# A change to a kernel

A Trainium2 kernel in Tile. Each change is traced through the code before it is run; then its result is given, and at the end why.

## The inputs

From the reference program:

~~~python
D_MODEL = 2048
BATCH = 1
SEQ = 512
DEPTH = 1
HEAD_DIM = 64
A_Q_HEADS = 16
A_KV_HEADS = 4
A_GROUP = A_Q_HEADS // A_KV_HEADS
WINDOW = 128
B_HEADS = 16
BLOCK = 128
D_FF = ((8 * D_MODEL // 3 + 255) // 256) * 256
EPS = 1e-6
A_Q_W = A_Q_HEADS * HEAD_DIM
A_KV_W = A_KV_HEADS * HEAD_DIM
B_W = B_HEADS * HEAD_DIM
IN_SPLITS = (A_Q_W, A_KV_W, A_KV_W, B_W, B_W, B_W, D_MODEL, D_MODEL)
IN_WIDTH = sum(IN_SPLITS)
IN_OFFSETS = tuple(int(o) for o in np.cumsum(IN_SPLITS)[:-1])
kernel_name = "hybrid_swa_sink_stickbreaking_gated"
_drawn_inputs = setup_inputs
def setup_inputs(seed: int = 0) -> dict:
    key = jax.random.key(seed)
    ks = jax.random.split(key, 12)
    f32 = jnp.float32
    def w(k, shape, fan_in):
        return jax.random.normal(k, shape, f32) * (fan_in ** -0.5)
    def gain(k, shape):
        return 1.0 + 0.02 * jax.random.normal(k, shape, f32)
    return {
        "x": jax.random.normal(ks[0], (BATCH, SEQ, D_MODEL), f32),
        "norm_mix_g": gain(ks[1], (DEPTH, D_MODEL)),
        "w_in": w(ks[2], (DEPTH, D_MODEL, IN_WIDTH), D_MODEL),
        "sink_logits": 0.5 * jax.random.normal(ks[3], (DEPTH, A_Q_HEADS), f32),
        "w_branch_a": w(ks[4], (DEPTH, A_Q_W, D_MODEL), A_Q_W),
        "w_branch_b": w(ks[5], (DEPTH, B_W, D_MODEL), B_W),
        "w_out": w(ks[6], (DEPTH, D_MODEL, D_MODEL), D_MODEL),
        "norm_ffn_g": gain(ks[7], (DEPTH, D_MODEL)),
        "w_ffn_in": w(ks[8], (DEPTH, D_MODEL, 2 * D_FF), D_MODEL),
        "w_ffn_down": w(ks[9], (DEPTH, D_FF, D_MODEL), D_FF),
        "norm_final_g": gain(ks[10], (D_MODEL,)),
    }
def setup_inputs(seed=0):
    import zlib
    import numpy as np
    out = dict(_drawn_inputs(seed))
    spreads = {}
    factors = {'norm_mix_g': 5.139, 'sink_logits': 16.011, 'norm_ffn_g': 4.046, 'norm_final_g': 8.205}
    for name, (base, spread) in spreads.items():
        noise = np.random.default_rng([zlib.crc32(name.encode()), seed]).standard_normal(out[name].shape)
        drawn = base * np.exp(spread * noise) if base else spread * noise
        out[name] = __import__('jax').numpy.asarray(drawn.astype(out[name].dtype))
    for name, factor in factors.items():
        out[name] = (out[name] * factor).astype(out[name].dtype)
    return out
~~~

## The kernel

This version passes the check below.

~~~python
from collections import deque
from contextlib import ExitStack
import concourse.bass as bass
import concourse.tile as tile
from concourse import mybir
from concourse.masks import make_identity
from concourse._compat import with_exitstack
F32 = mybir.dt.float32
F32R = mybir.dt.float32r
I32 = mybir.dt.int32
AF = mybir.ActivationFunctionType
ALU = mybir.AluOpType
AX = mybir.AxisListType
P = 128
T = 512
NT = T // P
D = 2048
KD = D // P
HD = 64
NHA = 16
NKV = 4
NHB = 16
DFF = 5632
KF = DFF // P
EPS = 1e-6
SCALE = 0.125
FAR = 3.0e38
GC = 256
O_QA = 0
O_KA = 1024
O_VA = 1280
O_QB = 1536
O_KB = 2560
O_VB = 3584
O_GA = 4608
O_GB = 6656
@with_exitstack
def kernel_body(
    ctx: ExitStack,
    tc: tile.TileContext,
    x: bass.AP,
    norm_mix_g: bass.AP,
    w_in: bass.AP,
    sink_logits: bass.AP,
    w_branch_a: bass.AP,
    w_branch_b: bass.AP,
    w_out: bass.AP,
    norm_ffn_g: bass.AP,
    w_ffn_in: bass.AP,
    w_ffn_down: bass.AP,
    norm_final_g: bass.AP,
    out: bass.AP,
):
    nc = tc.nc
    x, out = x[0], out[0]
    w_in, w_ba, w_bb, w_o = w_in[0], w_branch_a[0], w_branch_b[0], w_out[0]
    w_fi, w_fd = w_ffn_in[0], w_ffn_down[0]
    cp = ctx.enter_context(tc.tile_pool(name="cp", bufs=1))
    wp = ctx.enter_context(tc.tile_pool(name="wp", bufs=3))
    tp = ctx.enter_context(tc.tile_pool(name="tp", bufs=47))
    early = ctx.enter_context(ExitStack())
    pad = ctx.enter_context(tc.tile_pool(name="pad", bufs=1, side="right"))
    unused = pad.tile([P, 376], F32, tag="pad", name="pad")
    ep = early.enter_context(tc.tile_pool(name="ep", bufs=32, side="right"))
    ca = early.enter_context(tc.tile_pool(name="ca", bufs=1, side="right"))
    ps = ctx.enter_context(tc.tile_pool(name="ps", bufs=4, space=bass.MemoryType.PSUM))
    dp = ctx.enter_context(tc.tile_pool(name="dp", bufs=1, space=bass.MemoryType.DRAM))
    serial = [0]
    def uid(s):
        serial[0] += 1
        return f"{s}_{serial[0]}"
    def slot(s, dt=F32, w=T):
        return tp.tile([P, w], dt, tag="t", name=uid(s))
    def early_slot(s, dt=F32R):
        return ep.tile([P, T], dt, tag="e", name=uid(s))
    def early_const(s, w, dt=F32):
        return ca.tile([P, w], dt, tag=s, name=s)
    def small(s, w, dt=F32, bufs=2):
        return cp.tile([P, w], dt, tag=s, name=uid(s), bufs=bufs)
    def const(s, w, dt=F32):
        return cp.tile([P, w], dt, tag=s, name=s)
    def bank(tag):
        return ps.tile([P, T], F32, tag=tag, name=uid(tag))
    def f(ap):
        return ap.bitcast(F32)
    mm = nc.tensor.matmul
    def transpose(o, i):
        mm(o, lhsT=i, rhs=ident, is_transpose=True, start=True, stop=True)
    ident = const("ident", P)
    make_identity(nc, ident)
    nc.gpsimd.memset(unused[:, :8], 0.0)
    ones = const("ones", P)
    nc.vector.memset(ones, 1.0)
    def load_after(s, src, after):
        t = slot(s)
        nc.vector.tensor_copy(t[:, :1], after[:, :1])
        nc.sync.dma_start(out=t, in_=src)
        return t
    class Weights:
        AHEAD = 2
        def __init__(self):
            self.todo = deque()
            self.ready = deque()
        def add(self, w, k0, nk, c0, ncol):
            self.todo.append((w, k0, nk, c0, ncol))
        def split(self):
            if callable(self.todo[0][0]):
                self.ready.append(self.todo.popleft()[0]())
                return
            w, k0, nk, c0, ncol = self.todo.popleft()
            raw = wp.tile([P, 1024], F32, tag="raw", name=uid("raw"))
            n = nk * ncol
            nc.sync.dma_start(
                out=raw[:, :n].rearrange("p (k c) -> p k c", k=nk),
                in_=w[k0 * P : (k0 + nk) * P, c0 : c0 + ncol].rearrange("(k p) c -> p k c", p=P),
            )
            self.ready.append(self.parts(raw, nk, n))
        def parts(self, raw, nk=2, n=1024):
            hi = wp.tile([P, 1024], F32R, tag="whi", name=uid("whi"))
            lo = wp.tile([P, 1024], F32R, tag="wlo", name=uid("wlo"))
            self.cast = nc.scalar.copy(hi[:, :n], raw[:, :n])
            nc.vector.tensor_tensor(out=lo[:, :n], in0=raw[:, :n], in1=f(hi[:, :n]), op=ALU.subtract)
            return (
                hi[:, :n].rearrange("p (k c) -> p k c", k=nk),
                lo[:, :n].rearrange("p (k c) -> p k c", k=nk),
                nk,
            )
        def held(self, item, early):
            return callable(item) and not early and fp is None
        def fill(self):
            while self.todo and len(self.ready) <= self.AHEAD and not self.held(*self.todo[0][:2]):
                self.split()
        def next(self):
            self.fill()
            return self.ready.popleft()
    W = Weights()
    def plan_cols(w, nk, c0):
        for k in range(0, nk, 4):
            W.add(w, k, 4, c0, GC)
    def plan_rows(w, k0, nk, n):
        for k in range(0, nk, 2):
            W.add(w, k0 + k, 2, n * T, T)
    gates_at = {("a", 0): 1, ("a", 1): 1, ("a", 2): 1, ("a", 3): 1, ("b", 0): 2, ("b", 1): 2, ("b", 2): 3, ("b", 3): 5}
    order_in, ng = [O_KA, O_VA], 0
    for mixer, g in gates_at:
        order_in += [o + GC * g for o in ((O_QA,) if mixer == "a" else (O_VB, O_QB, O_KB))]
        for _ in range(gates_at[mixer, g]):
            order_in.append(O_GA + GC * ng)
            ng += 1
    assert ng == 16 and O_GB == O_GA + 8 * GC
    for k, n in ((0, 2), (2, 2), (4, 4), (8, 4), (12, 4)):
        W.add(w_in, k, n, order_in[0], GC)
    for c0 in order_in[1:]:
        plan_cols(w_in, KD, c0)
    for g in range(8):
        plan_cols(w_ba, 8, g * GC)
        plan_cols(w_bb, 8, g * GC)
    for n in range(4):
        plan_rows(w_o, 0, KD, n)
    ORDER = (("p1", "p5"), ("p6", "p3"), ("p7", "p2"), ("p4",))
    LAST_ORDER = (("p1", "p5"), ("p6", "p3"), ("p2", "p7"), ("p4",))
    def steps(nq, order):
        res = []
        for names in order:
            for i in range(nq + 2 * (len(names) - 1)):
                for e, name in reversed(list(enumerate(names))):
                    if 0 <= i - 2 * e < nq:
                        res.append((name, i - 2 * e))
        return res
    def plan_group(w, k0, nq, cols, first=False, order=ORDER):
        xt, zt, yt = [None] * nq, [None] * nq, [None] * nq
        def load(tag, j, h, c):
            if tag == "raw":
                t = wp.tile([P, 1024], F32, tag="raw", name=uid("raw"))
            else:
                t = fp.tile([P, 1024], F32, tag=tag, name=uid(tag), bufs=4)
            k = k0 + 4 * j
            nc.sync.dma_start(
                out=t.rearrange("p (k c) -> p k c", k=2),
                in_=w[k * P : (k + 4) * P, cols[c] : cols[c] + T].rearrange("(k h p) c -> h p k c", h=2, p=P)[h],
            )
            return t
        def plus(a, b):
            nc.vector.tensor_tensor(out=a, in0=a, in1=b, op=ALU.add)
        def item(name, j):
            if name == "p1":
                xt[j] = load("raw" if first and j < 2 else "wx", j, 0, 0)
            elif name == "p5":
                plus(xt[j], load("wx" if first and j else "raw", j, 0, 1))
            elif name == "p6":
                zt[j] = load("wz", j, 1, 1)
                plus(xt[j], zt[j])
            elif name == "p7":
                plus(zt[j], load("wx" if first else "raw", j, 0, 1))
            elif name == "p2":
                yt[j] = load("wz", j, 1, 0)
            elif name == "p4":
                plus(xt[j], yt[j])
            return W.parts(yt[j] if name == "p2" else zt[j] if name in ("p3", "p7") else xt[j])
        for i, (name, j) in enumerate(steps(nq, order)):
            W.todo.append((lambda name=name, j=j: item(name, j), first and i < 3))
    def product(forms, banks, first, last, chunk=None, tiles=(0, 1)):
        wh, wl, _ = chunk or W.next()
        for kk in range(2):
            a = forms[kk]
            for t in tiles:
                hi, lo = a[:, t * P : (t + 1) * P], a[:, (2 + t) * P : (3 + t) * P]
                one, end = first and kk == 0, last and kk == 1
                mm(banks[t], lhsT=hi, rhs=wh[:, kk, :], start=one, stop=False, skip_group_check=True)
                mm(banks[t], lhsT=hi, rhs=wl[:, kk, :], start=False, stop=False, skip_group_check=True)
                mm(banks[t], lhsT=lo, rhs=wh[:, kk, :], start=False, stop=end, skip_group_check=True)
        gap()
    def group(nq, forms, after, tail=False):
        u, c = [bank("mm") for _ in range(2)], None
        for name, j in steps(nq, LAST_ORDER if tail else ORDER):
            if tail and name == "p4":
                chunks = [W.next() for _ in range(nq)]
                for t in range(2):
                    for j in range(nq):
                        product([forms[2 * j + i][name] for i in range(2)], u, False, j == nq - 1, chunks[j], (t,))
                    after[name](u, (t,))
                return
            if name in ("p5", "p2") and j == 0:
                c = [bank("at") for _ in range(2)]
            to = u if name in ("p1", "p6", "p7", "p4") else c
            product([forms[2 * j + i][name] for i in range(2)], to, j == 0 and name in ("p1", "p5", "p2"), j == nq - 1)
            if j == nq - 1:
                after[name](to)
    def make_forms(e, o, new):
        H = T // 2
        a, b = slice(0, H), slice(H, T)
        tt = nc.vector.tensor_tensor
        res = {}
        def put(name, v):
            r = res[name] = new(name)
            nc.scalar.copy(r[:, a], v)
            tt(out=r[:, b], in0=v, in1=f(r[:, a]), op=ALU.subtract)
            return res
        yield put("p1", e[:, a])
        d = slot("d")
        tt(out=d[:, a], in0=e[:, b], in1=o[:, b], op=ALU.subtract)
        yield put("p5", d[:, a])
        tt(out=d[:, b], in0=d[:, a], in1=e[:, a], op=ALU.subtract)
        yield put("p6", d[:, b])
        g = slot("d")
        tt(out=g[:, a], in0=d[:, b], in1=o[:, a], op=ALU.add)
        yield put("p3", g[:, a])
        tt(out=g[:, b], in0=e[:, a], in1=e[:, b], op=ALU.subtract)
        yield put("p7", g[:, b])
        yield put("p2", o[:, a])
        yield put("p4", o[:, b])
    FORMS = ("p1", "p5", "p6", "p3", "p7", "p2", "p4")
    NPAIR = KF // 2
    DOWN_PARTS = (3, 3, 3, 2)
    for g in range(NPAIR // 2):
        plan_group(w_fi, 0, 4, (g * T, DFF + g * T), g == 0)
    k0 = 0
    for nq in DOWN_PARTS:
        for n in (0, 2):
            plan_group(w_fd, k0, nq, (n * T, (n + 1) * T), order=LAST_ORDER if k0 + 4 * nq == KF and n else ORDER)
        k0 += 4 * nq
    pieces = deque()
    step = [0]
    pace = [1.0, 0.0]
    def gap():
        step[0] += 1
        pace[1] = min(pace[1] + pace[0], 2.0)
        if pieces and pieces[0][0] <= step[0] and pace[1] >= 1.0:
            pace[1] -= 1.0
            pieces.popleft()[1]()
    def later(fn, delay=3):
        pieces.append((step[0] + delay, fn))
    def features(nk, hi, lo, banks):
        k = 0
        while k < nk:
            wh, wl, n = W.next()
            for kk in range(n):
                for m, b in enumerate(banks):
                    c = slice(m * P, (m + 1) * P)
                    mm(b, lhsT=wh[:, kk, c], rhs=hi[k], start=(k == 0), stop=False)
                    mm(b, lhsT=wh[:, kk, c], rhs=lo[k], start=False, stop=False)
                    mm(b, lhsT=wl[:, kk, c], rhs=hi[k], start=False, stop=(k == nk - 1))
                k += 1
                gap()
    def tokens(nk, hi, lo, banks):
        k = 0
        while k < nk:
            wh, wl, n = W.next()
            for kk in range(n):
                for t in range(NT):
                    o = banks[t // 2][:, (t % 2) * GC : (t % 2 + 1) * GC]
                    c = slice(t * P, (t + 1) * P)
                    first, last = k == 0 and t % 2 == 0, k == nk - 1 and t % 2 == 1
                    mm(o, lhsT=hi[k][:, c], rhs=wh[:, kk, :], start=first, stop=False)
                    mm(o, lhsT=hi[k][:, c], rhs=wl[:, kk, :], start=False, stop=False)
                    mm(o, lhsT=lo[k][:, c], rhs=wh[:, kk, :], start=False, stop=last)
                k += 1
                gap()
    def rsqrt_mean(o, ssum, w, tmp):
        v, r, q = tmp
        nc.vector.tensor_scalar(out=v, in0=ssum, scalar1=1.0 / D, scalar2=EPS, op0=ALU.mult, op1=ALU.add)
        nc.scalar.activation(out=r, in_=v, func=AF.Sqrt)
        nc.vector.reciprocal(q, r)
        nc.vector.tensor_tensor(out=r, in0=q, in1=v, op=ALU.mult)
        nc.vector.scalar_tensor_tensor(out=r, in0=r, scalar=-0.5, in1=q, op0=ALU.mult, op1=ALU.mult)
        nc.vector.scalar_tensor_tensor(out=o, in0=r, scalar=1.5, in1=q, op0=ALU.add, op1=ALU.mult)
    def along_rows(col):
        b = bank("at")
        for t in range(NT):
            diag = slot("diag", w=P)
            nc.vector.tensor_scalar(out=diag, in0=ident, scalar1=col[:, t : t + 1], scalar2=None, op0=ALU.mult)
            mm(b[:, t * P : (t + 1) * P], lhsT=ones, rhs=diag, start=True, stop=True)
        return b
    upper = []
    def split_features(b, g):
        hi, lo = early_slot("fh"), early_slot("fl")
        upper.append(nc.scalar.activation(out=hi, in_=b, func=AF.Copy, scale=g))
        nc.vector.scalar_tensor_tensor(out=lo, in0=b, scalar=g, in1=f(hi), op0=ALU.mult, op1=ALU.subtract)
        return hi, lo
    gcol = const("gcol", 2 * KD)
    grow = slot("grow", w=P)
    nc.scalar.dma_start(out=grow[:KD], in_=norm_mix_g[0].rearrange("(k p) -> k p", p=P))
    nc.scalar.dma_start(out=grow[KD : 2 * KD], in_=norm_ffn_g[0].rearrange("(k p) -> k p", p=P))
    sink = const("sink", NHA)
    nc.scalar.dma_start(out=sink, in_=sink_logits[0].partition_broadcast(P))
    XP = [(0, 256), (256, 256), (512, 512), (1024, 512), (1536, 512)]
    xs = {}
    def load_x(c):
        c0, n = XP[c]
        m = T // n
        for t in range(0, NT, m):
            s = slot("x").rearrange("p (t c) -> p t c", t=m)
            nc.sync.dma_start(
                out=s, in_=x[t * P : (t + m) * P, c0 : c0 + n].rearrange("(t p) c -> p t c", p=P)
            )
            for j in range(m):
                xs[c, t + j] = s[:, j]
    load_x(0)
    W.split()
    load_x(1)
    gb = bank("at")
    mm(gb[:, : 2 * KD], lhsT=grow[: 2 * KD], rhs=ident[: 2 * KD, : 2 * KD], is_transpose=True, start=True, stop=True)
    nc.vector.tensor_copy(gcol, gb[:, : 2 * KD])
    hh, hl = [None] * KD, [None] * KD
    ss = const("ss", NT * len(XP))
    def load_h(k):
        c = max(i for i, (c0, n) in enumerate(XP) if c0 <= k * P)
        j = k - XP[c][0] // P
        b = bank("at")
        for t in range(NT):
            transpose(b[:, t * P : (t + 1) * P], xs[c, t][:, j * P : (j + 1) * P])
        hh[k], hl[k] = split_features(b, gcol[:, k : k + 1])
    def squares(c):
        for t in range(NT):
            j = len(XP) * t + c
            nc.scalar.activation(out=xs[c, t], in_=xs[c, t], func=AF.Square, accum_out=ss[:, j : j + 1])
    kb = [bank("mm") for _ in range(2)]
    load_h(0)
    W.split()
    load_x(2)
    load_h(1)
    for c in range(len(XP)):
        if c + 3 < len(XP):
            load_x(c + 3)
        wh, wl, nk = W.next()
        for kk in range(nk):
            k = XP[c][0] // P + kk
            if k + 2 < KD:
                load_h(k + 2)
            for m in range(2):
                cc = slice(m * P, (m + 1) * P)
                mm(kb[m], lhsT=wh[:, kk, cc], rhs=hh[k], start=(k == 0), stop=False)
                mm(kb[m], lhsT=wh[:, kk, cc], rhs=hl[k], start=False, stop=False)
                mm(kb[m], lhsT=wl[:, kk, cc], rhs=hh[k], start=False, stop=(k == KD - 1))
    for c in range(len(XP)):
        with tc.issue_after(upper[min(KD - 1, XP[c][0] // P + 6)].ins):
            squares(c)
    dist = []
    for b, base in enumerate((0, P)):
        df = early_const(f"dist{b}", 2 * P)
        di = df.bitcast(I32)
        nc.gpsimd.iota(di, pattern=[[-1, 2 * P]], base=base, channel_multiplier=1)
        nc.vector.tensor_copy(df, di)
        nc.gpsimd.affine_select(
            out=df, in_=df, pattern=[[-1, 2 * P]], compare_op=ALU.is_ge, fill=FAR, base=base, channel_multiplier=1
        )
        nc.gpsimd.affine_select(
            out=df, in_=df, pattern=[[1, 2 * P]], compare_op=ALU.is_gt, fill=FAR, base=P - base, channel_multiplier=-1
        )
        dist.append(df)
    ssum = const("ssum", NT)
    nc.vector.tensor_reduce(out=ssum, in_=ss.rearrange("p (t c) -> p t c", t=NT), axis=AX.X, op=ALU.add)
    inv_tok = const("inv_tok", NT)
    rsqrt_mean(inv_tok, ssum, NT, [small(s, NT) for s in ("rv", "rr", "rq")])
    ib = along_rows(inv_tok)
    inv_bc, invq_bc = early_const("inv_bc", T), early_const("invq_bc", T)
    nc.scalar.copy(inv_bc, ib)
    nc.scalar.activation(out=invq_bc, in_=ib, func=AF.Copy, scale=SCALE)
    LOW, HIGH = slice(0, HD), slice(HD, P)
    def scaled(b, by):
        v = slot("v")
        nc.vector.tensor_tensor(out=v, in0=b, in1=by, op=ALU.mult)
        return v
    def split_q(b):
        v = scaled(b, invq_bc)
        res = []
        for me, other in ((LOW, HIGH), (HIGH, LOW)):
            s = slot("q", F32R)
            nc.scalar.copy(s[me], v[me])
            nc.vector.tensor_tensor(out=s[other], in0=v[me], in1=f(s[me]), op=ALU.subtract)
            res.append(s)
        return res
    def split_k(b):
        v = scaled(b, inv_bc)
        res, low = [], []
        for me, other in ((LOW, HIGH), (HIGH, LOW)):
            s, r = slot("kh", F32R), slot("kl", F32R)
            nc.scalar.copy(s[me], v[me])
            nc.scalar.copy(s[other], v[me])
            nc.vector.tensor_tensor(out=r[me], in0=v[me], in1=f(s[me]), op=ALU.subtract)
            nc.vector.tensor_tensor(out=r[other], in0=v[me], in1=f(s[me]), op=ALU.subtract)
            res.append(s)
            low.append(r)
        return res, low
    def split_v(banks):
        res = []
        for t in range(NT):
            b = banks[t // 2][:, (t % 2) * GC : (t % 2 + 1) * GC]
            b3 = b.rearrange("p (h e) -> p h e", e=HD)
            s = slot("vv", F32R)
            s3 = s.rearrange("p (h e) -> p h e", e=P)
            inv = inv_tok[:, t : t + 1]
            nc.scalar.activation(out=s3[:, :, :HD], in_=b3, func=AF.Copy, scale=inv)
            nc.vector.scalar_tensor_tensor(
                out=s3[:, :, HD:], in0=b3, scalar=inv, in1=f(s3[:, :, :HD]), op0=ALU.mult, op1=ALU.subtract
            )
            res.append(s)
        return res
    def halves_to(o, b, tmp, cols):
        nc.vector.tensor_tensor(out=o, in0=b[LOW, cols], in1=tmp[LOW, cols], op=ALU.add)
    gate_d = [dp.tile([P, T], F32, tag=f"gate{m}", name=f"gate{m}") for m in range(2 * KD)]
    gate_no = [0]
    def gates(n):
        for _ in range(n):
            g = gate_no[0]
            gate_no[0] += 1
            if g == 15:
                split_mixed(gate_tile[0])
            gbk = [bank("mm") for _ in range(2)]
            features(KD, hh, hl, gbk)
            for m in range(2):
                v = scaled(gbk[m], inv_bc)
                nc.scalar.dma_start(out=gate_d[2 * g + m], in_=v)
            gate_tile[0] = v
    gate_tile = [None]
    yh, yl = [None] * 16, [None] * 16
    def split_mixed(v):
        assert not pieces
        rows = [load_after("yr", y_d[k], v) for k in range(5)]
        for k in range(16):
            if k + 5 < 16:
                rows.append(load_after("yr", y_d[k + 5], v))
            yh[k], yl[k] = slot("yh", F32R), slot("yl", F32R)
            nc.scalar.copy(yh[k], rows[k])
            nc.vector.tensor_tensor(out=yl[k], in0=rows[k], in1=f(yh[k]), op=ALU.subtract)
    y_d = [dp.tile([P, T], F32, tag=f"y{k}", name=f"y{k}") for k in range(16)]
    kah, kal = [], []
    for m in range(2):
        v = scaled(kb[m], inv_bc)
        for me, other in ((LOW, HIGH), (HIGH, LOW)):
            a, b = slot("kah", F32R), slot("kal", F32R)
            nc.scalar.copy(a[me], v[me])
            nc.scalar.copy(a[other], v[me])
            nc.vector.tensor_tensor(out=b[me], in0=v[me], in1=f(a[me]), op=ALU.subtract)
            nc.vector.tensor_tensor(out=b[other], in0=v[me], in1=f(a[me]), op=ALU.subtract)
            kah.append(a)
            kal.append(b)
    vbanks = [bank("mm") for _ in range(2)]
    tokens(KD, hh, hl, vbanks)
    va = split_v(vbanks)
    Q = P // 4
    def unblock(z, n, share):
        t = slot("turned")
        z4 = z[:, : n * P].rearrange("p (n c q) -> p n c q", n=n, c=4)
        t4 = t[:, : n * P].rearrange("p (n r q) -> p n r q", n=n, r=4)
        for i in range(16):
            r, c = i // 4, i % 4
            copy = nc.scalar.copy if (i + 1) * share // 16 > i * share // 16 else nc.vector.tensor_copy
            if i % 4 == n % 4:
                copy = nc.gpsimd.tensor_copy
            copy(t4[c * Q : (c + 1) * Q, :, r], z4[r * Q : (r + 1) * Q, :, c])
        return t
    def split_turned(z, n, hi, lo, share):
        t = unblock(z, n, share)[:, : n * P]
        nc.scalar.copy(hi, t)
        nc.vector.tensor_tensor(out=lo, in0=t, in1=f(hi), op=ALU.subtract)
    def unit_a(g, i, q, y):
        st = {}
        k0 = max(0, i - 1) * P
        tiles = [i] if i == 0 else [i - 1, i]
        def scores():
            s = [slot("s"), slot("s")]
            mx, nm, rs, es = [small(n, 4, bufs=3) for n in ("mx", "nm", "rs", "es")]
            for j in range(2):
                b = bank("at")
                for h in range(2):
                    o = b[:, h * 2 * P : (h + 1) * 2 * P]
                    qs = q[2 * j + h][:, i * P : (i + 1) * P]
                    mm(o, lhsT=qs, rhs=kah[g][:, k0 : k0 + 2 * P], start=True, stop=False)
                    mm(o, lhsT=qs, rhs=kal[g][:, k0 : k0 + 2 * P], start=False, stop=True)
                for h in range(2):
                    o = slice(h * 2 * P, (h + 1) * 2 * P)
                    slope = 2.0 ** (-8.0 * (4 * g + 2 * j + h + 1) / NHA)
                    nc.vector.scalar_tensor_tensor(
                        out=s[j][:, o], in0=dist[min(i, 1)], scalar=-slope, in1=b[:, o], op0=ALU.mult, op1=ALU.add
                    )
                nc.vector.tensor_reduce(
                    out=mx[:, 2 * j : 2 * j + 2], in_=s[j].rearrange("p (h k) -> p h k", h=2), axis=AX.X, op=ALU.max
                )
            sk = sink[:, 4 * g : 4 * g + 4]
            nc.vector.tensor_tensor(out=mx, in0=mx, in1=sk, op=ALU.max)
            nc.vector.tensor_scalar(out=nm, in0=mx, scalar1=-1.0, scalar2=None, op0=ALU.mult)
            nc.vector.tensor_tensor(out=es, in0=sk, in1=mx, op=ALU.subtract)
            nc.scalar.activation(out=es, in_=es, func=AF.Exp)
            for h in range(4):
                o = s[h // 2][:, (h % 2) * 2 * P : (h % 2 + 1) * 2 * P]
                nc.scalar.activation(
                    out=o, in_=o, func=AF.Exp, bias=nm[:, h : h + 1], accum_out=rs[:, h : h + 1]
                )
            nc.vector.tensor_tensor(out=rs, in0=rs, in1=es, op=ALU.add)
            nc.vector.reciprocal(es, rs)
            for h in range(4):
                o = s[h // 2][:, (h % 2) * 2 * P : (h % 2 + 1) * 2 * P]
                nc.vector.tensor_scalar(out=o, in0=o, scalar1=es[:, h : h + 1], scalar2=None, op0=ALU.mult)
            st["s"] = s
        def turn(j):
            z = slot("z")
            for m in range(2):
                a = st["s"][m].rearrange("p (h k) -> p h k", h=2)[:, :, j * P : (j + 1) * P]
                nc.vector.transpose(z[:, m * 2 * P : (m + 1) * 2 * P].rearrange("p (h k) -> p h k", h=2), a)
            ph, pl = slot("ph", F32R), slot("pl", F32R)
            split_turned(z, NT, ph, pl, 10)
            st["p", j] = (ph, pl)
        def values():
            b = bank("at")
            n = len(tiles)
            for j, t in enumerate(tiles):
                vv = va[t][:, g * P : (g + 1) * P]
                ph, pl = st["p", j]
                mm(b, lhsT=vv, rhs=ph, start=(j == 0), stop=False)
                mm(b, lhsT=vv, rhs=pl, start=False, stop=(j == n - 1))
            tmp = slot("tmp")
            nc.scalar.copy(tmp[LOW], b[HIGH])
            for h in range(4):
                halves_to(y[h // 2][(LOW, HIGH)[h % 2], i * P : (i + 1) * P], b, tmp, slice(h * P, (h + 1) * P))
            if i == NT - 1:
                for j in range(2):
                    nc.scalar.dma_start(out=y_d[2 * g + j], in_=y[j])
        return scores, [lambda j=j: turn(j) for j in range(len(tiles))], values
    history = []
    def push_a(unit):
        history.append(unit)
        n = len(history) - 1
        if unit is not None:
            later(unit[0])
        if n >= 2 and history[n - 2] is not None:
            for fn in history[n - 2][1]:
                later(fn)
        if n >= 3 and history[n - 3] is not None:
            later(history[n - 3][2])
    for g in range(4):
        qb = [bank("mm") for _ in range(2)]
        features(KD, hh, hl, qb)
        q = split_q(qb[0]) + split_q(qb[1])
        y = [None, None]
        def lazy(g=g, q=q, y=y):
            for i in range(NT):
                u = unit_a(g, i, q, y)
                if i == 0:
                    first = u[2]
                    def start(first=first, y=y):
                        y[0], y[1] = slot("ya"), slot("ya")
                        first()
                    u = (u[0], u[1], start)
                push_a(u)
        lazy()
        pace[0] = 0.36
        gates(gates_at["a", g])
    for _ in range(3):
        push_a(None)
    def strictly_before(ap, fill):
        nc.gpsimd.affine_select(
            out=ap, in_=ap, pattern=[[-1, P]], compare_op=ALU.is_gt, fill=fill, base=0, channel_multiplier=1
        )
    zero = slot("zero", w=P)
    nc.gpsimd.memset(zero, 0.0)
    corner = [[early_const(f"corner{e}{j}", 2 * P, F32R) for j in range(2)] for e in range(2)]
    for pair in corner:
        for c in pair:
            nc.vector.tensor_copy(c[:, :P], zero)
    def head_b(h, q, kh, kl, v, y):
        st = {}
        def scores(i):
            n = (i + 1) * P
            w = max(n, 2 * P)
            b = bank("at")
            qs = q[:, i * P : (i + 1) * P]
            mm(b[:, :w], lhsT=qs, rhs=kh[:, :w], start=True, stop=False)
            mm(b[:, :w], lhsT=qs, rhs=kl[:, :w], start=False, stop=True)
            if i == 3:
                a = slot("a")[:, :n]
            elif i == 2:
                st["a02"] = slot("a")
                a = st["a02"][:, P:]
            elif i == 1:
                a = slot("a")[:, :n]
            else:
                a = st["a02"][:, :P]
            fl = slot("fl")[:, :n]
            nc.scalar.activation(out=fl, in_=b[:, :n], func=AF.Sigmoid, scale=-1.0)
            strictly_before(fl[:, n - P :], 1.0)
            nc.scalar.activation(out=a, in_=b[:, :n], func=AF.Sigmoid)
            strictly_before(a[:, n - P :], 0.0)
            nc.vector.tensor_tensor_scan(fl[:, ::-1], fl[:, ::-1], fl[:, ::-1], 1.0, ALU.mult, ALU.bypass)
            nc.vector.tensor_tensor(out=a[:, : n - 1], in0=a[:, : n - 1], in1=fl[:, 1:n], op=ALU.mult)
            st["a", i] = a
        def turn(j):
            w = (NT - j) * P
            z = slot("z")
            for i in range(j, NT):
                nc.vector.transpose(z[:, (i - j) * P : (i - j + 1) * P], st["a", i][:, j * P : (j + 1) * P])
            if j == NT - 1:
                th, tl = corner[h % 2]
                oh, ol = th[:, P:], tl[:, P:]
            else:
                th, tl = slot("ath", F32R)[:, :w], slot("atl", F32R)[:, :w]
                oh, ol = th, tl
            split_turned(z, NT - j, oh, ol, 8)
            st["t", j] = (th, tl)
        def values():
            b = bank("at")
            c = h % 4
            vv = [v[j][:, c * P : (c + 1) * P] for j in range(NT)]
            mm(b, lhsT=vv[0], rhs=st["t", 0][0], start=True, stop=False)
            for j in (1, 2, 3):
                for t in st["t", j]:
                    mm(b[:, min(j, 2) * P :], lhsT=vv[j], rhs=t, start=False, stop=False)
            mm(b, lhsT=vv[0], rhs=st["t", 0][1], start=False, stop=True)
            tmp = slot("tmp")
            nc.scalar.copy(tmp[LOW], b[HIGH])
            if h % 2 == 0:
                y[0] = slot("yb")
            halves_to(y[0][(LOW, HIGH)[h % 2]], b, tmp, slice(0, T))
            if h % 2 == 1:
                nc.scalar.dma_start(out=y_d[8 + h // 2], in_=y[0])
        return scores, turn, values
    heads = []
    pace_b = 0.45
    def push_b(head):
        heads.append(head)
        n = len(heads) - 1
        for i in (3, 2, 1, 0):
            if head is not None:
                later(lambda i=i: head[0](i))
            if n >= 1 and heads[n - 1] is not None:
                later(lambda j=3 - i, hd=heads[n - 1]: hd[1](j))
        if n >= 2 and heads[n - 2] is not None:
            later(heads[n - 2][2])
    for g in range(4):
        vbanks = [bank("mm") for _ in range(2)]
        tokens(KD, hh, hl, vbanks)
        v = split_v(vbanks)
        qb = [bank("mm") for _ in range(2)]
        features(KD, hh, hl, qb)
        q = split_q(qb[0]) + split_q(qb[1])
        kbk = [bank("mm") for _ in range(2)]
        features(KD, hh, hl, kbk)
        pace[0] = pace_b
        for pr in range(2):
            kh, kl = split_k(kbk[pr])
            y = [None]
            for e in range(2):
                push_b(head_b(4 * g + 2 * pr + e, q[2 * pr + e], kh[e], kl[e], v, y))
        if g == 3:
            push_b(None)
            push_b(None)
            pace[0] = len(pieces) / (16.0 * (gates_at["b", g] - 1) - 6)
        gates(gates_at["b", g])
    v = gate_tile[0]
    mh, ml = [None] * KD, [None] * KD
    for g in range(8):
        sg = []
        for m in range(4):
            sg.append(load_after("sg", gate_d[(m // 2) * KD + 2 * g + m % 2], v))
        for s in sg:
            nc.scalar.activation(out=s, in_=s, func=AF.Sigmoid)
        ab = [bank("mm") for _ in range(2)]
        features(8, yh[:8], yl[:8], ab)
        for m in range(2):
            nc.vector.tensor_tensor(out=sg[m], in0=ab[m], in1=sg[m], op=ALU.mult)
        bb = [bank("mm") for _ in range(2)]
        features(8, yh[8:], yl[8:], bb)
        for m in range(2):
            k = 2 * g + m
            nc.vector.tensor_tensor(out=sg[2 + m], in0=bb[m], in1=sg[2 + m], op=ALU.mult)
            nc.vector.tensor_tensor(out=sg[m], in0=sg[m], in1=sg[2 + m], op=ALU.add)
            mh[k], ml[k] = early_slot("mh"), early_slot("ml")
            nc.scalar.copy(mh[k], sg[m])
            nc.vector.tensor_tensor(out=ml[k], in0=sg[m], in1=f(mh[k]), op=ALU.subtract)
        v = sg[1]
    x2_d = [[dp.tile([P, T], F32, tag=f"x2_{t}{n}", name=f"x2_{t}{n}") for n in range(4)] for t in range(NT)]
    ss2 = const("ss2", 4 * NT)
    xforms = [None] * (KD // 2)
    xs2 = [None] * KD
    fp = None
    def rows(nk, hi, lo, banks):
        k = 0
        while k < nk:
            wh, wl, n = W.next()
            for kk in range(n):
                for t in range(NT):
                    c = slice(t * P, (t + 1) * P)
                    mm(banks[t], lhsT=hi[k][:, c], rhs=wh[:, kk, :], start=(k == 0), stop=False)
                    mm(banks[t], lhsT=hi[k][:, c], rhs=wl[:, kk, :], start=False, stop=False)
                    mm(banks[t], lhsT=lo[k][:, c], rhs=wh[:, kk, :], start=False, stop=(k == nk - 1))
                k += 1
                gap()
    def square_of(x, to):
        o = slot("j", w=x.shape[-1])
        nc.scalar.activation(out=o, in_=x, func=AF.Square, accum_out=to)
    def form_slot(p, name):
        if p >= 5:
            return fp.tile([P, T], F32R, tag="fx", name=uid("fx"), bufs=21)
        return slot("fx", F32R)
    def turn_x1(k, xr, tag):
        g = gcol[:, KD + k : KD + k + 1]
        if k < KD - 4:
            z = slot("z")
            for t in range(NT):
                nc.vector.transpose(z[:, t * P : (t + 1) * P], xr[t][:, (k % 4) * P : (k % 4 + 1) * P])
            v = unblock(z, NT, 8)
            nc.scalar.activation(out=v, in_=v, func=AF.Copy, scale=g)
        else:
            b = bank(tag)
            for t in range(NT):
                transpose(b[:, t * P : (t + 1) * P], xr[t][:, (k % 4) * P : (k % 4 + 1) * P])
            v = slot("turned")
            nc.scalar.activation(out=v, in_=b, func=AF.Copy, scale=g)
        xs2[k] = v
        if k % 2 and k < KD // 2 + 2:
            forms_of(k // 2)
    def forms_of(p):
        for xforms[p] in make_forms(xs2[2 * p], xs2[2 * p + 1], lambda name: form_slot(p, name)):
            pass
    for n in range(4):
        tag = ("mm", "at")[n % 2]
        xr = [load_after("x2", x[t * P : (t + 1) * P, n * T : (n + 1) * T], v) for t in range(NT)]
        ob = [bank(tag) for _ in range(NT)]
        rows(KD, mh, ml, ob)
        if n == 3:
            while pieces:
                pieces.popleft()[1]()
            early.close()
            fp = ctx.enter_context(tc.tile_pool(name="fp", bufs=1, side="right", reuse_waits="tile"))
            W.fill()
        for t in range(NT):
            nc.vector.tensor_tensor(out=xr[t], in0=xr[t], in1=ob[t], op=ALU.add)
            square_of(xr[t], ss2[:, 4 * t + n : 4 * t + n + 1])
            nc.gpsimd.dma_start(out=x2_d[t][n], in_=xr[t])
        v = xr[0]
        if n < 3:
            for k in range(4 * n, 4 * n + 4):
                later(lambda k=k, xr=xr, tag=tag: turn_x1(k, xr, tag), 4)
    for k in range(KD - 4, KD):
        turn_x1(k, xr, tag)
    inv2 = const("inv2", NT)
    def norm2():
        with tc.issue_after(W.cast.ins):
            nc.vector.tensor_reduce(out=inv2, in_=ss2.rearrange("p (t c) -> p t c", t=NT), axis=AX.X, op=ALU.add)
            rsqrt_mean(inv2, inv2, NT, [small(s, NT) for s in ("rv", "rr", "rq")])
    late = [make_forms(xs2[2 * p], xs2[2 * p + 1], lambda name, p=p: form_slot(p, name)) for p in (5, 6, 7)]
    for _ in range(2):
        for p, gen in enumerate(late):
            xforms[5 + p] = next(gen)
    for _ in range(3):
        for gen in late:
            later(lambda gen=gen: next(gen), 1)
    for gen in late:
        later(lambda gen=gen: [None for _ in gen], 1)
    later(norm2, 1)
    form_d = [
        {name: dp.tile([P, T], F32R, tag=f"f{p}{name}", name=f"f{p}{name}") for name in FORMS} for p in range(NPAIR)
    ]
    def gate_up(g, loads=None):
        st = {}
        def and_load(fn, n):
            def both(b):
                fn(b)
                for _ in range(n if loads else 0):
                    next(loads)
            return both
        def copies(key):
            def fn(b):
                st[key] = [slot(key) for _ in range(2)]
                for i in range(2):
                    nc.scalar.copy(st[key][i], b[i])
            return fn
        def times(i, t, gate, sl, up):
            inv = inv2[:, t : t + 1]
            nc.scalar.activation(out=sl, in_=gate, func=AF.Silu, scale=inv)
            nc.vector.scalar_tensor_tensor(out=up, in0=up, scalar=inv, in1=sl, op0=ALU.mult, op1=ALU.mult)
            st["u", t] = up
        def p3(b):
            for i in range(2):
                nc.vector.tensor_tensor(out=st["t"][i], in0=b[i], in1=st["t"][i], op=ALU.subtract)
        def p7(b):
            for i in range(2):
                nc.vector.tensor_tensor(out=st["c"][i], in0=st["c"][i], in1=b[i], op=ALU.subtract)
        def p2(b):
            for i in range(2):
                nc.vector.tensor_tensor(out=st["a"][i], in0=st["a"][i], in1=b[i], op=ALU.add)
                times(i, i, st["a"][i], st["a"][i], st["t"][i])
        def p4(b):
            for i in range(2):
                times(i, 2 + i, b[i], slot("sl"), st["c"][i])
            for q in range(4):
                later(lambda q=q: turn(q), 2)
                if q % 2:
                    for part in range(3):
                        later(lambda q=q, part=part: forms(2 * g + q // 2, part), 2)
        def turn(q):
            b = bank("at")
            for t in range(NT):
                transpose(b[:, t * P : (t + 1) * P], st["u", t][:, q * P : (q + 1) * P])
            v = slot("e")
            nc.scalar.copy(v, b)
            st["e", q % 2] = v
        def forms(p, part):
            if part == 0:
                st["gen"] = make_forms(st["e", 0], st["e", 1], lambda name: slot("fo", F32R))
            for res in st["gen"]:
                name = list(res)[-1]
                nc.gpsimd.dma_start(out=form_d[p][name], in_=res[name])
                if len(res) in (2, 4):
                    return
        group(4, xforms, {"p1": copies("a"), "p5": copies("c"), "p6": and_load(copies("t"), 2), "p3": p3, "p7": and_load(p7, 2), "p2": p2, "p4": p4})
    x2 = [[None] * 4 for _ in range(NT)]
    sst = const("sst", 4 * NT)
    gf = [None] * 4
    def load_x2(n, half):
        for t in (2 * half, 2 * half + 1):
            x2[t][n] = slot("x2")
            nc.gpsimd.dma_start(out=x2[t][n], in_=x2_d[t][n])
    FIRST_READ = {"p1": (0, 0), "p5": (1, 1), "p6": (1, 0), "p4": (0, 1)}
    def load_forms(p0, np):
        res = [{} for _ in range(np)]
        for name in FORMS:
            if p0 == 0 and name in FIRST_READ:
                load_x2(*FIRST_READ[name])
            for i in range(np):
                if i % 2 == 0:
                    res[i][name] = fp.tile([P, T], F32R, tag="fx", name=uid("fx"), bufs=21)
                else:
                    res[i][name] = slot("fx", F32R)
                nc.gpsimd.dma_start(out=res[i][name], in_=form_d[p0 + i][name])
            yield res
        if p0 == 0:
            for name in FIRST_READ:
                n, half = FIRST_READ[name]
                load_x2(n + 2, half)
        yield res
    pace[0] = 1.0
    loads = load_forms(0, 2 * DOWN_PARTS[0])
    for g in range(NPAIR // 2):
        gate_up(g, loads if g == NPAIR // 2 - 1 else None)
    def finish(t):
        tot, inv = small("tot", 1), small("inv3", 1)
        nc.vector.tensor_reduce(out=tot, in_=sst[:, 4 * t : 4 * t + 4], axis=AX.X, op=ALU.add)
        rsqrt_mean(inv, tot, 1, [small(s, 1) for s in ("ra", "rb", "rc")])
        for m in (2, 0, 3, 1):
            o = x2[t][m]
            if m < 2:
                nc.scalar.activation(out=o, in_=o, func=AF.Copy, scale=inv)
            else:
                nc.vector.scalar_tensor_tensor(out=o, in0=o, scalar=inv, in1=gf[m], op0=ALU.mult, op1=ALU.mult)
            queue = nc.sync if m % 2 == 0 else nc.gpsimd
            queue.dma_start(out=out[t * P : (t + 1) * P, m * T : (m + 1) * T], in_=o)
    def down(nq, forms, n, last):
        def into(half, col, op, done=False, end=False):
            def fn(b, tiles=(0, 1)):
                for i in tiles:
                    t, m = 2 * half + i, n + col
                    o = x2[t][m]
                    nc.vector.tensor_tensor(out=o, in0=o, in1=b[i], op=op)
                    if last and done:
                        square_of(o, sst[:, 4 * t + m : 4 * t + m + 1])
                    if last and done and m < 2:
                        nc.vector.tensor_tensor(out=o, in0=o, in1=gf[m], op=ALU.mult)
                    if last and end:
                        finish(t)
            return fn
        add, sub = ALU.add, ALU.subtract
        group(
            nq,
            forms,
            {
                "p1": into(0, 0, add),
                "p5": into(1, 1, add),
                "p6": into(0, 1, sub),
                "p3": into(0, 1, add, True),
                "p7": into(1, 1, sub, True),
                "p2": into(0, 0, add, True, n == 2),
                "p4": into(1, 0, add, True, n == 2),
            },
            last and n == 2,
        )
    p0 = 0
    for part, nq in enumerate(DOWN_PARTS):
        last = part == len(DOWN_PARTS) - 1
        for dforms in loads:
            pass
        if last:
            for n in range(4):
                gf[n] = slot("gf")
                nc.sync.dma_start(out=gf[n], in_=norm_final_g[n * T : (n + 1) * T].partition_broadcast(P))
        for n in (0, 2):
            down(nq, dforms, n, last)
            if last and n == 0:
                nc.scalar.activation(out=unused[:, 8:9], in_=sst[:, 9:10], func=AF.Sqrt)
        while pieces:
            pieces.popleft()[1]()
        p0 += 2 * nq
        if not last:
            loads = load_forms(p0, 2 * DOWN_PARTS[part + 1])
_INS = [
    "x",
    "norm_mix_g",
    "w_in",
    "sink_logits",
    "w_branch_a",
    "w_branch_b",
    "w_out",
    "norm_ffn_g",
    "w_ffn_in",
    "w_ffn_down",
    "norm_final_g",
]
_OUTS = [((1, T, D), "float32")]
def kernel(**inputs):
    import numpy as _np
    import concourse.bacc as _bacc
    from concourse.bass_utils import run_bass_kernel_spmd as _run
    nc = _bacc.Bacc("TRN2", target_bir_lowering=False, num_devices=1)
    arrays, args = {}, []
    for name in _INS:
        a = _np.ascontiguousarray(inputs[name])
        arrays[f"in_{name}_dram"] = a
        args.append(nc.dram_tensor(f"in_{name}_dram", a.shape, mybir.dt.from_np(a.dtype), kind="ExternalInput").ap())
    for i, (shape, dtype) in enumerate(_OUTS):
        dt = mybir.dt.from_np(_np.dtype(dtype))
        args.append(nc.dram_tensor(f"out_{i}_dram", shape, dt, kind="ExternalOutput").ap())
    with tile.TileContext(nc, schedule_with_timeline_sim=True) as tc:
        kernel_body(tc, *args)
    r = _run(nc, [arrays], core_ids=[0])
    return r.results[0]["out_0_dram"]
~~~

## The check

Each version is built for the chip and then run in the instruction-level simulator with its race detector on. The run must end, and the outputs must be finite and agree with the reference within bounds. A version can fail by a data race, a semaphore race, a deadlock, NaN or inf, wrong values, a read of memory that it has not written, or a refusal by the build. The simulator fills memory that was never written with NaN and refuses most reads of bytes that still belong to an earlier tile. Tile gives a tile its slot at its first write; tiles of one tag take their slots in the order in which the code first writes them, while other ready work may be reordered; a deadlock over slots is found when the kernel is built. The race detector takes semaphore waits and drains, with what follows from them, as order. Queue order serves between TensorE's matmuls and transposes, except in the row-tile case below; on another engine it does not order a compute instruction's write after an earlier compute instruction's read, whatever the distance. It also counts as data races, when nothing orders them, two engines on one PSUM bank and 32-partition quadrant, reads included; two matmuls from different row tiles of one tiling mode into one bank and quadrant; and two Pool instructions in which different Q7 cores both read or both write the same 16 partitions, the cores being counted from each operand's start partition. A wait on an engine's compute instruction covers its earlier compute instructions. Most reads of SBUF or PSUM bytes last written under another tensor's name are refused, padding included.

## Change 1, to the kernel above

~~~diff
--- before.py
+++ after.py
@@ -779,15 +779,16 @@
             nc.vector.tensor_reduce(out=inv2, in_=ss2.rearrange("p (t c) -> p t c", t=NT), axis=AX.X, op=ALU.add)
             rsqrt_mean(inv2, inv2, NT, [small(s, NT) for s in ("rv", "rr", "rq")])
     late = [make_forms(xs2[2 * p], xs2[2 * p + 1], lambda name, p=p: form_slot(p, name)) for p in (5, 6, 7)]
-    for _ in range(2):
-        for p, gen in enumerate(late):
-            xforms[5 + p] = next(gen)
-    for _ in range(3):
+    for p, gen in enumerate(late):
+        xforms[5 + p] = next(gen)
+    def next_form(gen):
+        with tc.issue_after(W.cast.ins):
+            next(gen)
+    for name in FORMS[1:]:
         for gen in late:
-            later(lambda gen=gen: next(gen), 1)
-    for gen in late:
-        later(lambda gen=gen: [None for _ in gen], 1)
-    later(norm2, 1)
+            later(lambda gen=gen: next_form(gen), 1)
+        if name == "p5":
+            later(norm2, 1)
     form_d = [
         {name: dp.tile([P, T], F32R, tag=f"f{p}{name}", name=f"f{p}{name}") for name in FORMS} for p in range(NPAIR)
     ]
~~~

### Trace

**1. The diff, hunk by hunk.**
- The two direct rounds of `next(gen)` over `late` (p1 and p5 of pairs 5, 6, 7) become one direct round (p1). This touches the `fx` tiles in `fp` and the `slot("d")` tiles of tag `t` in `tp` (47 slots).
- `next_form` is new. It wraps `next(gen)` in `tc.issue_after(W.cast.ins)`.
- Three queued rounds (p6, p3, p7) plus one exhausting round become six queued rounds, `FORMS[1:]` = p5, p6, p3, p7, p2, p4, with three pieces each.
- `later(norm2, 1)` moves from last place to just behind the p5 round. It touches `inv2` and the small `rv/rr/rq` tiles.

**2. When the pieces run.** At n == 3 `while pieces` empties the queue, and `turn_x1` for k = 12..15 runs directly. The new pieces are therefore alone, due at step+1. `pace[0] = 1.0` makes `pace[1] >= 1.0` hold at every gap, so exactly one piece leaves per `product`:
- gaps 1–3: p5 of pairs 5, 6, 7
- gap 4: norm2
- gaps 5–7: p6
- gaps 8–10: p3
- gaps 11–13: p7
- gaps 14–16: p2
- gaps 17–19: p4

**3. Does a product look up a form that is not made yet?** `steps(4, ORDER)` gives the products p1:0, p1:1, p5:0, p1:2, p5:1, p1:3, p5:2, p5:3 as numbers 1–8. Then come p6:0, p6:1, p3:0, p6:2, p3:1, p6:3, p3:2, p3:3 as 9–16, the p7/p2 mix as 17–24, and p4 as 25–28.
- p5:2 is product 7 and reads pair 5's p5, made at gap 1. p5:3 is product 8 and reads pairs 6 and 7, made at gaps 2 and 3.
- p6:2 is product 12 against gap 5. p3:2 is product 15 against gap 8, and p3:3 is product 16 against gaps 9 and 10.
- p7:2 is product 20 against gap 11, p2:2 is product 23 against gap 14, and p4:2 is product 27 against gap 17.

`xforms[5 + p] = next(gen)` stores the dict `res`, which `put` goes on filling. No KeyError arises. The last `next` returns the p4 yield, so no StopIteration is raised either.

**4. norm2 earlier.** It reads `ss2`, written by `square_of` before the queue was built, and writes `inv2`, first read in `times` after product 24. `W.cast` exists by then, because `W.parts` set it. This closes.

**5. The `issue_after` edges.** The block adds edges only for instructions on the cast's engine, which is ScalarE: the `nc.scalar.copy` inside `put`. The cast was traced earlier, so the edge points backwards in the code. By itself this makes no cycle.

**6. Slots of `fx`.** `form_slot` sends p >= 5 to `fp` with `bufs=21`, and 3 pairs × 7 forms = 21. There is room for all. The first-write order there is now p1 ×3, p5 ×3, p6 ×3, p3 ×3, p7 ×3, p2 ×3, p4 ×3.

**7. Slots of tag `t`: what is held throughout.** Pairs 0–4 take `slot("fx", F32R)`, which is 5 × 7 = 35 tiles. `xforms` is read by all eleven groups, so none is released in group 0. That leaves 47 − 35 = 12 slots. `xs2[10..15]`, that is e and o of pairs 5, 6, 7, are `slot("turned")` tiles and take 6 of them. The lifetimes in `make_forms` are:
- d ends with `tt(out=g[:, a], in0=d[:, b], in1=o[:, a]...)`, in the p3 piece.
- e ends with `tt(out=g[:, b], in0=e[:, a], in1=e[:, b]...)`, in the p7 piece.
- g ends with `put("p7", ...)`.
- o ends with `put("p4", o[:, b])`.

**8. Do the old lifetimes fit 12?** Before the change the three d came at once (6+3 = 9), and p3 ran at gaps 4–6. Each g there briefly made 10 and then released its d, so the count was 9 by gap 6. `copies("a")` after product 6 made 11. p7 at gaps 7 and 8 released e5 and e6, giving 9, and `copies("c")` after product 8 made 11. Gap 9 released e7, and the exhausting pieces at gaps 10–12 released the rest before `copies("t")` at product 14. That version fits with one slot to spare.

**9. The same count after the change.**
- Gaps 1–3: d5, d6, d7 bring 6 to 9.
- After product 6: `copies("a")` takes two, giving 11.
- Gap 8: p3 of pair 5 takes g5, giving 12, then releases d5, giving 11.
- After product 8, p5 has j == 3 and `copies("c")` runs `st[key] = [slot(key) for _ in range(2)]`. c[0] makes 12, and c[1] finds no free slot.
- Gap 9: g6 is next in tag order, behind c[1].

Who can release a slot for c[1]? Work that is ready may be moved ahead. The write of `g[:, b]` for pair 5 is a VectorE instruction whose tile g5 already has its slot. It needs no `fx` tile, so it may run early and release e5. c[1] then takes e5's slot.

**10. Who can then release a slot for g6?** The 12 slots hold o5, e6, o6, e7, o7, d6, d7, g5, a[0], a[1], c[0], c[1].
- d6 and e6 end with writes of g6 itself. d7 and e7 end with writes of g7, which is first written after g6.
- g5 ends with `put("p7")` of pair 5. Its `fx` tile comes in first-write order behind p3 of pairs 6 and 7, which read g6 and g7.
- o5 ends with p4 of pair 5, and o6 and o7 with p4 of theirs. These tiles stand later still in the `fx` order.
- a[0] and a[1] are last used through `p2(b)` and the later turns, after product 24, which needs p2 of pairs 5–7. These stand behind p3 of pair 6.
- c[0] and c[1] are changed in `p7(b)`, after product 22, and used as `up` after p4. These also stand behind the missing forms.
- The 35 held forms are read again by later products, such as p3:3 (product 16), which itself reads p3 of pair 6.

Every holder waits for a write that comes after g6, and g6 waits for a holder. The cycle is closed.

**11. Could an earlier tile still give a slot back?** The `xr`, `j`, `z`, `mh` and `sg` tiles are either in `ep` or finished by instructions traced before group 0 that do not depend on these forms. All of them count as free already in steps 8–9. No spare slot is left out.

**12. Remaining places.** `small` tiles have bufs=2 and norm2 is their only user here. The PSUM banks are untouched, and the operands are the same instructions as before.

**13. Weighing.** The lookup order and norm2 close. The slot count does not: d, e, o and g of pairs 5–7 now outlive `copies("c")`, 12 rotating slots are filled, and g6 can never get one. This does not depend on timing, since the order of first writes fixes it. The forecast is a slot deadlock found when the kernel is built.

Verdict before the run: it deadlocks (chance of passing: 4 in 100).

### Result

The version deadlocked.

~~~text
DeadlockException: Deadlock detected!
Tile raw_2024_13186 (needed by I-13187, InstDMACopy from kernel.py::178) is waiting for a slot of tag 'raw' of pool 'wp' (bufs=3); all of that tag's slots are held by raw_1874_12244, raw_1877_12274, raw_2014_13140.
Tile d_1943_12738 (needed by I-12739, InstTensorTensor from kernel.py::246) is waiting for a slot of tag 't' of pool 'tp' (bufs=47); all of that tag's slots are held by a_1928_12667, a_1929_12668, c_1939_12718, c_1940_12719, d_1905_12562, d_1912_12588, d_1937_12713, fx_1728_11233, fx_1730_11238, fx_1731_11242, fx_1733_11247, fx_1734_11251, fx_1735_11254, fx_1736_11257, fx_1744_11336, fx_1746_11341, fx_1747_11345, fx_1749_11350, fx_1750_11354, fx_1751_11357, fx_1752_11360, fx_1790_11651, fx_1792_11656, fx_1793_11660, fx_1795_11665, fx_1796_11669, fx_1797_11672, fx_1798_11675, fx_1806_11754, fx_ [cut]
Tile wx_2017_13159 (needed by I-13160, InstDMACopy from kernel.py::178) is waiting for a slot of tag 'wx' of pool 'fp' (bufs=4); all of that tag's slots are held by wx_1902_12544, wx_1914_12593, wx_2004_13096, wx_2007_13114.
Tile wz_1990_12984 (needed by I-12985, InstDMACopy from kernel.py::178) is waiting for a slot of tag 'wz' of pool 'fp' (bufs=4); all of that tag's slots are held by wz_1945_12743, wz_1953_12787, wz_1973_12899, wz_1983_12944.
Tile whi_1974_12901 (needed by I-12903, InstTensorCopy from kernel.py::121) is waiting for a slot of tag 'whi' of pool 'wp' (bufs=3); all of that tag's slots are held by whi_1960_12830, whi_1966_12856, whi_1970_12878.
If the tiles on a line above must be live at the same time, raise bufs= for their tag or give some of them another tag.
  line 963, in kernel: with tile.TileContext(nc, schedule_with_timeline_sim=True) as tc:
~~~

## Trying a fix

Steps 9 and 10 found it: `d_1943_12738` is likely the second g, refused by tag 't' (bufs=47). Its cut list shows a_1928, a_1929, c_1939, c_1940, d_1905, d_1912 and d_1937. Each pair's p7 must follow its p3, releasing e and g before the next g.

~~~diff
--- before.py
+++ after.py
@@ -785,9 +785,11 @@
         with tc.issue_after(W.cast.ins):
             next(gen)
-    for name in FORMS[1:]:
+    for gen in late:
+        later(lambda gen=gen: next_form(gen), 1)
+    later(norm2, 1)
+    for count in (3, 2):
         for gen in late:
-            later(lambda gen=gen: next_form(gen), 1)
-        if name == "p5":
-            later(norm2, 1)
+            for _ in range(count):
+                later(lambda gen=gen: next_form(gen), 1)
     form_d = [
         {name: dp.tile([P, T], F32R, tag=f"f{p}{name}", name=f"f{p}{name}") for name in FORMS} for p in range(NPAIR)
~~~

Pair 5 runs p6, p3, p7 at gaps 5 to 7, pair 6 at 8 to 10, pair 7 at 11 to 13. Beyond the 35 held forms the count is 11 after `copies("a")`, 9 after gap 7, 11 after `copies("c")`, and 12 at gap 9, which just fits 47. Every form still precedes its product. The risks are that exact fit and a second fault hidden behind the deadlock, such as one in the earlier norm2; a pass is likely. Chance of passing: 85 in 100.

The patched version passed the check.

The pass confirms that the patched order builds and keeps the values right in the simulator; it was not run on a chip. The fault is cured. Given up is the round-by-round order of p6 to p4. By count, making p5 directly again would also fit, at the cost of part of the change. That each pair must release e and g "before the next g" is false as a need: the first kernel ran three p3 pieces before any p7.

## Why change 1 failed

The deciding rule is in the check's text: tiles of one tag are first written in the order in which the code writes them, so a blocked first write also holds back every later one of its tag. Before the change p5 was made directly and `norm2` stood last, so the p7 pieces of pairs 5 and 6 stood at gaps 7 and 8, ahead of `copies("c")`, and gave back e and g in time.

On a chip. The build stops while the instructions are being ordered, so no program exists and nothing reaches a chip.

The trace in hindsight. The forecast was right, and steps 9 and 10 decided it. The message shows that `copies("c")` got both of its slots. Its line 246 is `tt(out=g[:, a], ...)`, so `d_1943_12738` is a g; `d_1937_12713`, numbered just before the two c tiles, is g5, and the refused tile is g6.

Step 8 is false in "released e5 and e6, giving 9". Each p7 piece also performs `put("p7", g[:, b])`, the last use of g, so g5 and g6 are freed too and the count is 7; after `copies("c")` it is 9, not 11. The old peak of 11, reached after `copies("a")`, and so the one spare slot, stands.

Step 10 is false in "and the later turns": the last reader of a is `times` in `p2`, and `turn` reads `st["u", t]`, which is a `t` or `c` tile. Its example for the 35 held forms is false too: p3:3 reads pairs 6 and 7, while the forms of pairs 0–4 are read by products with j = 0 to 2. The conclusion is unaffected.

Step 13 is false in "d, e, o and g of pairs 5–7 now outlive `copies("c")`": d5 is released by the write of g5, the slot of e5 goes to c[1], and g6 and g7 have no slot yet.

To carry over. When staged work is spread over more steps, count, at each later allocation of the same tag, the inputs and scratch tiles its unfinished stages still hold. Then ask whether the next first write in tag order can run without a slot that only that write or later ones release.
